# A change to a kernel

A Trainium2 kernel in raw Bass. Each change is traced through the code before it is run; then its result is given, and at the end why.

## The inputs

From the reference program:

~~~python
D_MODEL = 1024
BATCH = 1
SEQ = 512
DEPTH = 2
DEC_BATCH = 8
DEC_SEQ = 4
PAST_LEN = 512
PAGE_SIZE = 128
N_MIXERS = 2
N_CONV_LAYERS = (DEPTH + 1) // 2
N_SB_LAYERS = DEPTH // 2
CONV_WIDTH = 31
N_HEADS = 16
HEAD_DIM = D_MODEL // N_HEADS
Q_BLOCK = 128
N_GROUPS = 4
EXPERTS_PER_GROUP = 8
N_EXPERTS = N_GROUPS * EXPERTS_PER_GROUP
TOP_K_FINE = 2
D_EXPERT = D_MODEL // 4
NORM_EPS = 1e-6
LN_EPS = 1e-5
SB_BIAS_INIT = -6.0
kernel_name = "hybrid_conformer_conv_stickbreaking_hmoe_step"
_drawn_inputs = setup_inputs
def setup_inputs(seed: int = 0) -> dict:
    key = jax.random.key(seed)
    ks = jax.random.split(key, 32)
    f32 = jnp.float32
    def nrm(k, shape, scale):
        return jax.random.normal(k, shape, f32) * scale
    n_pages = PAST_LEN // PAGE_SIZE
    n_used = DEC_BATCH * n_pages
    n_pool = n_used + n_used // 4
    perm = jax.random.permutation(ks[5], n_pool)
    page_table = perm[:n_used].reshape(DEC_BATCH, n_pages).astype(jnp.int32)
    D = D_MODEL
    return {
        "x_prompt": nrm(ks[0], (BATCH, SEQ, D), 1.0),
        "x_sample": nrm(ks[1], (DEC_BATCH, DEC_SEQ, D), 1.0),
        "state_conv": nrm(ks[2], (N_CONV_LAYERS, DEC_BATCH, CONV_WIDTH - 1, D), 1.0),
        "cache_k": nrm(ks[3], (N_SB_LAYERS, n_pool, PAGE_SIZE, N_HEADS, HEAD_DIM), 1.0),
        "cache_v": nrm(ks[4], (N_SB_LAYERS, n_pool, PAGE_SIZE, N_HEADS, HEAD_DIM), 1.0),
        "page_table": page_table,
        "norm_mix": 1.0 + nrm(ks[6], (DEPTH, D), 0.05),
        "norm_ffn": 1.0 + nrm(ks[7], (DEPTH, D), 0.05),
        "norm_final": 1.0 + nrm(ks[8], (D,), 0.05),
        "conv_w_pw1": nrm(ks[9], (N_CONV_LAYERS, D, 2 * D), D ** -0.5),
        "conv_b_pw1": nrm(ks[10], (N_CONV_LAYERS, 2 * D), 0.02),
        "conv_w_dw": nrm(ks[11], (N_CONV_LAYERS, CONV_WIDTH, D), CONV_WIDTH ** -0.5),
        "conv_b_dw": nrm(ks[12], (N_CONV_LAYERS, D), 0.02),
        "conv_ln_g": 1.0 + nrm(ks[13], (N_CONV_LAYERS, D), 0.05),
        "conv_ln_b": nrm(ks[14], (N_CONV_LAYERS, D), 0.02),
        "conv_w_pw2": nrm(ks[15], (N_CONV_LAYERS, D, D), D ** -0.5),
        "conv_b_pw2": nrm(ks[16], (N_CONV_LAYERS, D), 0.02),
        "sb_w_qkv": nrm(ks[17], (N_SB_LAYERS, D, 3 * D), D ** -0.5),
        "sb_w_o": nrm(ks[18], (N_SB_LAYERS, D, D), D ** -0.5),
        "sb_logit_bias": SB_BIAS_INIT + nrm(ks[26], (N_SB_LAYERS, N_HEADS), 0.1),
        "moe_w_coarse": nrm(ks[19], (DEPTH, D, N_GROUPS), D ** -0.5),
        "moe_b_coarse": nrm(ks[20], (DEPTH, N_GROUPS), 0.01),
        "moe_w_fine": nrm(ks[21], (DEPTH, N_GROUPS, D, EXPERTS_PER_GROUP), D ** -0.5),
        "moe_b_fine": nrm(ks[22], (DEPTH, N_GROUPS, EXPERTS_PER_GROUP), 0.01),
        "moe_w_gate": nrm(ks[23], (DEPTH, N_EXPERTS, D, D_EXPERT), D ** -0.5),
        "moe_w_up": nrm(ks[24], (DEPTH, N_EXPERTS, D, D_EXPERT), D ** -0.5),
        "moe_w_down": nrm(ks[25], (DEPTH, N_EXPERTS, D_EXPERT, D), D_EXPERT ** -0.5),
    }
def setup_inputs(seed=0):
    import zlib
    import numpy as np
    out = dict(_drawn_inputs(seed))
    spreads = {}
    factors = {'sb_logit_bias': 31.688,
     'moe_b_coarse': 4.832,
     'moe_b_fine': 3.698,
     'cache_k': 8.0,
     'cache_v': 8.0,
     'sb_w_o': 8.0}
    for name, (base, spread) in spreads.items():
        noise = np.random.default_rng([zlib.crc32(name.encode()), seed]).standard_normal(out[name].shape)
        drawn = base * np.exp(spread * noise) if base else spread * noise
        out[name] = __import__('jax').numpy.asarray(drawn.astype(out[name].dtype))
    for name, factor in factors.items():
        out[name] = (out[name] * factor).astype(out[name].dtype)
    return out
~~~

## The kernel

This version passes the check below. Parts that the changes do not touch are left out, as marked.

~~~python
import concourse.bass as bass
from concourse import mybir
import numpy as np
from contextlib import ExitStack
F32 = mybir.dt.float32
BF16 = mybir.dt.bfloat16
I32 = mybir.dt.int32
U32 = mybir.dt.uint32
ALU = mybir.AluOpType
ACT = mybir.ActivationFunctionType
AX = mybir.AxisListType
P = 128
D = 1024
KT = D // P
SEQ = 512
DB, DS = 8, 4
NS = DB * DS
TOK = SEQ + NS
NB = SEQ // P + 1
ROWS = [P] * (SEQ // P) + [NS]
# ... lines 21 to 23 left out
DIAGS = TAPS_LAST
# ... lines 25 to 30 left out
NG, EPG = 4, 8
NE = NG * EPG
NR = 8 + NE
FE = D // 4
CAP = 64
OVERS = -(-TOK // CAP) - 1
RIN, RDN, EARLY = 7, 5, 5
FAR = 1.0e6
IDLE = 4096.0
NORM_EPS, LN_EPS = 1e-6, 1e-5
NEG = -1.0e30
SOFT = 30.0
V_DW, V_MIX, V_FFN, V_B1, V_BDW, V_LNG, V_LNB, NV = 0, 31, 33, 35, 37, 38, 39, 40
A_HN = 0
A_HT = A_HN + NB * D
A_XS = A_HT + KT * TOK + 32
FG = 2 * KT * FE
FD = FE * D // P
A_FFN = 5120
A_IN = 6080
# ... lines 51 to 56 left out
        self.eng, self.sem, self.n = eng, sem, 0
# ... lines 58 to 63 left out
        self.eng, self.sem, self.it, self.per, self.n = eng, sem, it, per, 0
# ... lines 65 to 69 left out
class Kernel:
    def __init__(self, nc, ctx, dram):
# ... lines 72 to 74 left out
        self.X = self.sb("X", [P, NB, D])
        self.arena = self.sb("arena", [P, A_END])
        self.ident = self.sb("ident", [P, P])
        self.before = self.sb("before", [P, P])
# ... lines 79 to 87 left out
        self.vec = self.sb("vec", [P, KT, NV])
        self.wr = self.sb("wr", [P, 2, KT, NR])
        self.br = self.sb("br", [P, 2, NR])
        self.ss = self.sb("ss", [P, NB])
        self.rstd = self.sb("rstd", [P, NB])
        self.wts = self.sb("wts", [P, NB, 2])
        self.dealt = self.sb("dealt_gain", [P, 2, KT])
        self.over = self.sb("over", [P, 1], I32)
        self.eps = self.sb("eps", [P, 1])
        self.scaled = [self.sb(f"scale_diagonal{v}", [P, P]) for v in range(2)]
        self.lg = self.region(A_LG, NB, NR)
        self.feed = [None, None]
        self.psum = ctx.enter_context(nc.psum_tensor("psum", [P, 8 * 512], F32))
        self.ps = [self.psum[:, 512 * i:512 * i + 512] for i in range(8)]
        self.hn_dram = nc.dram_tensor("rows_in", [TOK, D], F32, kind="Internal").ap()
        self.y_dram = nc.dram_tensor("rows_out", [2 * TOK, D], F32, kind="Internal").ap()
    def sb(self, name, shape, dt=F32):
        return self.ctx.enter_context(self.nc.sbuf_tensor(name, shape, dt))
    def sem(self, name):
        self.sems.append(self.nc.alloc_semaphore(name=name))
        return self.sems[-1]
# ... lines 109 to 114 left out
    def region(self, at, *dims):
        n = 1
        for x in dims:
            n *= x
        assert at + n <= A_END
        v = self.arena[:, at:at + n]
        if len(dims) == 1:
            return v
        names = "abcd"[:len(dims)]
        return v.rearrange(f"p ({' '.join(names)}) -> p {' '.join(names)}", **dict(zip(names[1:], dims[1:])))
    def HN(self):
# ... lines 126 to 136 stand in the diff
        self.s_in = [K.sem(f"ffn{layer}_win{u}") for u in range(RIN)]
        self.s_down = [K.sem(f"ffn{layer}_wdown{u}") for u in range(RDN)]
        self.s_rows = K.sem(f"ffn{layer}_rows_in")
    def into(self, sp, e):
        load_expert_in(self.K, sp, self.layer, e, (e + 1) % RIN, self.s_in[(e + 1) % RIN])
    def down(self, sp, e):
        load_expert_down(self.K, sp, self.layer, e, e % RDN, self.s_down[e % RDN])
    def early(self, sp):
        for e in range(EARLY):
            self.into(sp, e)
    def late(self, sp, free, router):
        self.down(sp, 0)
        self.down(sp, 1)
        self.into(sp, free)
        for e in range(2, RDN):
            self.down(sp, e)
        sp.wait_ge(router.s["sums"], NB)
    def landed_in(self, eng, e):
        eng.wait_ge(self.s_in[(e + 1) % RIN], 32 * (e // RIN + 1))
    def landed_down(self, eng, e):
        eng.wait_ge(self.s_down[e % RDN], 16 * (e // RDN + 1))
ORDER = (0, 1, NB - 1, 2, 3)
LAST = NB - 1
class RouterRows:
    def __init__(self, K, layer, added, added_s, at):
        self.K, self.layer, self.added, self.added_s = K, layer, added, added_s
        self.s = {n: K.sem(f"router{layer}_{n}") for n in ("square", "root", "rs", "hn", "turned", "xt", "xtb", "sums", "lg", "zero")}
        self.XT = [K.region(at + D * v, KT, P) for v in range(2)]
        self.t_ps = K.psum[:, 0:2 * 512].rearrange("p (k t) -> p k t", t=P)
# ... lines 166 to 172 left out
    def act_scaled(self, act, i):
        K, s, b = self.K, self.s, ORDER[i]
        r, HN, a = ROWS[ORDER[i]], self.K.HN(), self.K.nc.scalar
# ... lines 176 to 193 left out
        K, b = self.K, ORDER[i]
# ... lines 195 to 205 left out
        K, b = self.K, ORDER[i]
# ... lines 207 to 219 left out
        K, b = self.K, ORDER[i]
# ... lines 221 to 224 left out
        K, b = self.K, ORDER[i]
# ... lines 226 to 230 left out
        K.nc.vector.scalar_tensor_tensor(out=K.lg[0:r, b, :], in0=self.l_ps[0:r, b, :], scalar=K.rstd[0:r, b:b + 1],
                                         in1=K.br[0:r, self.layer, :], op0=ALU.mult, op1=ALU.add).then_inc(self.s["lg"], 1)
# ... lines 233 to 260 left out
    def dve_program(self, dve, add, add_s):
# ... lines 262 to 277 left out
        add(3, 1)
# ... lines 279 to 326 stand in the diff
    at = K.kv_early + 2 * NPG * D + KT * CW * i if i < 2 else K.kv_late + 2 * NPG * D + KT * CW * (i % 2)
# ... lines 328 to 330 left out
def load_qkv_chunk(K, sp, i):
    part = (1, 2, 0)[i // 4]
    cols = slice(part * D + CW * (i % 4), part * D + CW * (i % 4 + 1))
    sp.dma_start(qkv_chunk_place(K, i), K.d["sb_w_qkv"][0].rearrange("(k p) c -> p k c", p=P)[:, :, cols]).then_inc(qkv_chunk_sem(K, i), 16)
def attention_places(K):
    at = A_XS
    K.QT, K.KTr = K.region(at, KT, TOK), K.region(at + KT * TOK, KT, TOK)
    K.VN = K.HN()
    at += 2 * KT * TOK
    K.a0 = at
    K.kv_early = at + KT * TOK + NB * D + 4 * KT * P
    K.kv_late = at
    K.keys_in = [K.kv_early, K.kv_early + NPG * D]
    K.values_in = [K.kv_late, K.kv_late + NPG * D]
    K.s_qw = [K.nc.alloc_semaphore(name=f"qkv_w{u}") for u in range(4)]
def attention_layout(K):
    K.s_keys = [K.sem(f"pages_keys{v}") for v in range(2)]
    K.s_values = [K.sem(f"pages_values{v}") for v in range(2)]
    K.ptab = K.sb("ptab", [1, DB * NPG], I32)
    K.sbb = K.sb("sbb", [P, NH])
    K.s_small = K.sem("attn_small")
# ... lines 352 to 358 left out
def stage_qkv(K):
    nc, d = K.nc, K.d
    s = {n: K.sem(f"qkv_{n}") for n in ("p0", "p1", "a", "v", "step", "turned", "ra", "rv", "out")}
    HT, VN = K.HT(), K.VN
    KN = K.region(K.kv_early + 2 * NPG * D, NB, D)
    GW = P // 4
# ... lines 365 to 367 left out
    mm = nc.tensor.matmul
# ... lines 369 to 379 left out
    with nc.Block() as block:
        @block.sync
        def _(sp):
# ... lines 383 to 397 left out
            for i in range(7, CHUNKS):
                chunk_used(sp, i - 2)
                load_qkv_chunk(K, sp, i)
                if i == 9:
                    for b, r in enumerate(ROWS):
                        sp.wait_ge(s["ra"], b + 1)
                        sp.wait_ge(s["rv"], b + 1)
                        dst = d["k_rows_p"][0, 0, P * b:P * b + r] if b < NB - 1 else d["k_rows_s"][0].rearrange("s t h c -> (s t) h c")
# ... lines 406 to 490 left out
        def _(act):
            a = nc.scalar
            plain = lambda o, i: a.activation(o, i, ACT.Copy)
            for t in range(KT):
                tile_out(act, 0, t, 0, plain)
            for t in range(STEPS):
                if t % 2 == 0:
                    step_out(act, t, plain, s["a"])
                g = t - AHEAD
                if 0 <= g < GROUPS and g % 2 == 0:
                    rows_out(act, g, plain, s["ra"])
            for t in range(KT):
                tile_out(act, 1, t, 0, lambda o, i: a.activation(o, i, ACT.Copy, scale=DH ** -0.5))
        @block.vector
        def _(dve):
            v = nc.vector
            for t in range(KT):
                tile_out(dve, 0, t, 1, v.tensor_copy)
            for t in range(STEPS):
                if t % 2:
                    step_out(dve, t, v.tensor_copy, s["v"])
                g = t - AHEAD
                if 0 <= g < GROUPS and g % 2:
                    rows_out(dve, g, v.tensor_copy, s["rv"])
            for t in range(KT):
                tile_out(dve, 1, t, 1, lambda o, i: v.tensor_scalar(o, i, DH ** -0.5, None, ALU.mult))
def stage_sample_attention(K):
# ... lines 518 to 524 left out
    PAIRS = DB // 2
    GW = P // 4
# ... lines 527 to 540 left out
    lo, sp_, A = rows(NK), rows(NK), rows(NK)
# ... lines 542 to 555 left out
    mm = nc.tensor.matmul
# ... lines 557 to 568 left out
        def _(sp):
            for p in range(PAIRS):
                if p < PAIRS - 1:
                    sp.wait_ge(s["t"], NCH * p + KT)
                    load_pages(K, sp, 2 * p + 2, K.keys_in[0], "k", K.s_keys[0])
                if p > 0:
                    sp.wait_ge(s["av"], p)
                    for u in range(2):
                        load_pages(K, sp, 2 * p + u, K.values_in[u], "v", K.s_values[u])
                if p < PAIRS - 1:
                    sp.wait_ge(s["t"], NCH * (p + 1))
                    load_pages(K, sp, 2 * p + 3, K.keys_in[1], "k", K.s_keys[1])
        @block.gpsimd
        def _(pool):
            g = nc.gpsimd
            v4 = maskT.rearrange("p s (h t) -> p s h t", t=DS)
            g.memset(maskT, 1.0).then_inc(s["mask"], 1)
            pool.wait_ge(s["mask"], 1)
            g.affine_select(out=v4, in_=v4, compare_op=ALU.is_ge, fill=0.0, base=0,
                            pattern=[[-DS, DB], [0, NH], [0, DS]], channel_multiplier=1).then_inc(s["mask"], 1)
            pool.wait_ge(s["mask"], 2)
            g.affine_select(out=v4, in_=v4, compare_op=ALU.is_gt, fill=0.0, base=0,
                            pattern=[[DS, DB], [0, NH], [1, DS]], channel_multiplier=-1).then_inc(s["mask"], 1)
# ... lines 592 to 675 left out
        def _(act):
            a = nc.scalar
            a.preload_act_table_set("natural_log_exp_and_others")
            def keys(p, first, last):
                keys_out(act, lambda o, i: a.activation(o, i, ACT.Copy), True, p, first, last)
            keys(0, 0, NCH)
            for p in range(PAIRS):
                more = p + 1 < PAIRS
                act.wait_ge(s["c"], p + 1)
                a.activation(lo, lo, ACT.Exp).then_inc(s["e"], 1)
                act.wait_ge(s["e"], p + 1)
                a.activation(lo, lo, ACT.Ln, bias=1.0).then_inc(s["l"], 1)
                if more:
                    keys(p + 1, 0, 6)
                act.wait_ge(s["tt"], p + 1)
                a.activation(A, A, ACT.Exp).then_inc(s["ea"], 1)
                if more:
                    keys(p + 1, 6, 8)
                act.wait_ge(s["atr"], p + 1)
                if p > 0:
                    act.wait_ge(s["av"], p)
                a.activation(AT[:, 0:NPG, :], K.ps[7].rearrange("p (g r) -> p g r", r=P), ACT.Copy)
                a.activation(AT[0:NS, NPG, :], ATn, ACT.Copy).then_inc(s["at"], 1)
                if more:
                    keys(p + 1, 8, NCH)
# ... lines 701 to 769 left out
def stage_prompt_attention(K):
# ... lines 771 to 779 left out
    NC = SEQ + 2 * YW
# ... lines 781 to 783 left out
    A = [K.region(at + v * NC, NC) for v in range(3)]; at += 3 * NC
    swap = K.region(at, KT, 2, HQ); at += KT * 2 * HQ
    assert at <= K.kv_early
    K.wo = K.region(A_W2, KT, D)
    K.s_wo = K.sem("wo")
# ... lines 789 to 791 left out
    mm = nc.tensor.matmul
    X = lambda t: t[:, 0:SEQ]
    Y = lambda t: t[:, SEQ:NC].rearrange("p (i q) -> p i q", i=2)
# ... lines 795 to 798 left out
    with nc.Block() as block:
        @block.sync
        def _(sp):
            for m in range(1, KT):
                for q in range(2):
                    for i in range(2):
                        sp.dma_start(swap[64 - 64 * q:128 - 64 * q, m, i, :], both[i][64 * q:64 * q + 64, m, HQ:SEQ]).then_inc(s_swap[m - 1], 16)
                if m == 2:
                    sp.dma_start(K.wo, d["sb_w_o"][0].rearrange("(k p) c -> p k c", p=P)).then_inc(K.s_wo, 16)
# ... lines 808 to 893 left out
        def _(dve):
            vec = nc.vector
# ... lines 896 to 921 left out
        def _(pool):
            def below(x, n):
                return nc.gpsimd.affine_select(out=x, in_=x, compare_op=ALU.is_gt, fill=0.0, base=0,
                                               pattern=[[0, n], [1, P]] if n > 1 else [[1, P]], channel_multiplier=-1)
            def diagonals_y(t):
                below(diag2(t), 2)
                return below(Y(t)[:, 1, HQ:YW], 1)
            def diagonal_x(t):
                return below(t[:, 0:P], 1)
            for e in range(NH):
                pool.wait_ge(s["my"], e + 1)
                diagonals_y(sp_[e % 2]).then_inc(s["smy"], 1)
                if e >= 1:
                    pool.wait_ge(s["eay"], e)
                    diagonals_y(A[(e - 1) % 3]).then_inc(s["amy"], 1)
                    pool.wait_ge(s["eax"], e)
                    diagonal_x(A[(e - 1) % 3]).then_inc(s["amx"], 1)
                pool.wait_ge(s["mx"], e + 1)
                diagonal_x(sp_[e % 2]).then_inc(s["smx"], 1)
            pool.wait_ge(s["eay"], NH)
            diagonals_y(A[(NH - 1) % 3]).then_inc(s["amy"], 1)
            pool.wait_ge(s["eax"], NH)
            diagonal_x(A[(NH - 1) % 3]).then_inc(s["amx"], 1)
def stage_project(K):
    nc = K.nc
    s = {n: K.sem(f"wo_{n}") for n in ("y", "ys", "added", "added_s")}
    K.feed[1] = Feed(K, 1)
    OT, GW = K.HT(), P // 4
    rows = RouterRows(K, 1, s["added"], s["added_s"], A_IN + 6 * FG)
    with nc.Block() as block:
        @block.sync
        def _(sp):
            K.feed[1].early(sp)
            sp.wait_ge(s["y"], 8)
            sp.wait_ge(s["ys"], 1)
            K.feed[1].late(sp, 6, rows)
        @block.gpsimd
        def _(pool):
            nc.gpsimd.memset(K.lg[:, NB - 1, :], 0.0).then_inc(rows.s["zero"], 1)
        @block.tensor
        def _(pe):
            def y(b, n, k0, k1):
                i = 2 * b + n
                if k0 == 0 and i >= 4:
                    pe.wait_ge(s["added"], i - 3)
                for k in range(k0, k1):
                    last = nc.tensor.matmul(K.ps[4 + i % 4][:], OT[:, k, b * P:(b + 1) * P], K.wo[:, k, n * 512:(n + 1) * 512],
                                            start=(k == 0), stop=(k == KT - 1))
                if k1 == KT:
                    last.then_inc(s["y"], 1)
            def ys():
                for k in range(KT):
                    for j in range(4):
                        last = nc.tensor.matmul(K.ps[2][GW * j:GW * (j + 1), 0:2 * P], OT[:, k, SEQ:TOK], K.wo[:, k, 2 * P * j:2 * P * (j + 1)],
                                                start=(k == 0), stop=(k == KT - 1))
                last.then_inc(s["ys"], 1)
            rows.pe_program(pe, y, ys)
        @block.scalar
        def _(act):
            nc.scalar.preload_act_table_set("sqrt_and_others")
            rows.act_program(act)
        @block.vector
        def _(dve):
            def add(b, n):
                i = 2 * b + n
                dve.wait_ge(s["y"], i + 1)
                x = K.X[:, b, n * 512:(n + 1) * 512]
                nc.vector.tensor_tensor(x, x, K.ps[4 + i % 4][:], ALU.add).then_inc(s["added"], 1)
            def add_s():
                dve.wait_ge(s["ys"], 1)
                for j in range(4):
                    x = K.X[0:NS, 4, 2 * P * j:2 * P * (j + 1)]
# ... lines 994 to 1026 stand in the diff
    K.w2 = K.region(A_W2, KT, D)
    K.s_cw = [K.sem(f"conv_w{u}") for u in range(3)]
    K.s_hist, K.s_w2, K.s_b2 = K.sem("conv_hist"), K.sem("conv_w_pw2"), K.sem("conv_b_pw2")
    K.b2 = K.region(27792, D)
    K.s_br = K.sem("setup_br")
# ... lines 1032 to 1035 left out
def stage_conv(K):
    nc, d = K.nc, K.d
    conv_places(K)
    n0 = {n: K.sem(f"norm_mix0_{n}") for n in ("square", "root", "rs", "diag", "turned", "out")}
    s_vec, s_c, s_t, s_t2, s_v = (K.sem(f"setup_{n}") for n in ("vec", "const", "turn", "vec_out", "out"))
    s_x = [K.sem(f"setup_x{b}") for b in range(NB)]
    s_pool, s_low, s_place = K.sem("setup_pool"), K.sem("setup_low"), K.sem("setup_place")
    K.feed[0] = Feed(K, 0)
# ... lines 1044 to 1047 left out
    HT = K.HT()
    GW = P // 4
# ... lines 1050 to 1055 left out
    diag = [K.region(at + v * DIAGS * P, DIAGS, P) for v in range(2)]; at += 2 * DIAGS * P
    assert at <= 19600
    tail = K.region(A_IN, 2, D)
    rows, low, place = K.region(A_W2, D), K.region(A_W2 + D, 2), K.region(A_W2 + D + 2, 2, NB, 2)
# ... lines 1060 to 1069 left out
    vec = K.vec
    NHR = DB // 2 * HIST
    ntaps = [TAPS_PE] * (KT - 1) + [TAPS_LAST]
    mm = nc.tensor.matmul
# ... lines 1074 to 1081 left out
    router = RouterRows(K, 0, s["added"], s["added_s"], A_IN + 2 * D)
    with nc.Block() as block:
        @block.sync
        def _(sp):
# ... lines 1086 to 1116 left out
            sp.wait_ge(s["halves"], KT)
            sp.wait_ge(s["bias"], 1)
            K.feed[0].early(sp)
            sp.wait_ge(s_out, 16 * (1 + DB))
            sp.wait_ge(s["y"], 8)
            sp.wait_ge(s["ys"], 1)
            K.feed[0].late(sp, 5, router)
        @block.gpsimd
        def _(pool):
            chain = Chain(pool, s_pool)
            nc.gpsimd.memset(K.ident[:], 0.0)
# ... lines 1128 to 1321 left out
        def _(dve):
# ... lines 1323 to 1344 left out
                v.tensor_scalar(K.scaled[b % 2][0:r, 0:r], K.ident[0:r, 0:r], K.rstd[0:r, b:b + 1], None, ALU.mult).then_inc(n0["diag"], 1)
# ... lines 1346 to 1415 left out
                v.tensor_tensor(C[:, ct, :, 0:P], acc[0].rearrange("p (g t) -> p g t", t=P), acc[1].rearrange("p (g t) -> p g t", t=P), ALU.add).then_inc(s["halves"], 1)
# ... lines 1417 to 1420 left out
            mean, rstd = mr[:, 0, :], mr[:, 1, :]
# ... lines 1422 to 1439 left out
                v.tensor_tensor(c, c, spread(g, 1), ALU.mult).then_inc(s["scaled"], 1)
# ... lines 1441 to 1445 left out
                v.tensor_tensor(x, x, K.ps[4 + i % 4][:], ALU.add).then_inc(s["added"], 1)
# ... lines 1447 to 1455 left out
def down_place(K, u):
    return K.region(A_DOWN + u * FD, FE // P, D)
def load_expert_in(K, sp, layer, e, u, sem):
    into = in_place(K, u)
    for m, name in enumerate(("moe_w_gate", "moe_w_up")):
        sp.dma_start(into[:, m], K.d[name][layer, e].rearrange("(p k) f -> p k f", p=P)).then_inc(sem, 16)
def load_expert_down(K, sp, layer, e, u, sem):
    sp.dma_start(down_place(K, u), K.d["moe_w_down"][layer, e].rearrange("(p j) c -> p j c", p=P)).then_inc(sem, 16)
def stage_ffn(K, layer):
    nc, d = K.nc, K.d
    L = f"ffn{layer}_"
    NJ = FE // P
    PAIRS = NE // 2
# ... lines 1469 to 1475 stand in the diff
    s_gather, s_gather1, s_store = K.sem(f"{L}gather"), K.sem(f"{L}gather_pair1"), K.sem(f"{L}store")
    s_back = [K.sem(f"{L}back{b}") for b in range(NB)]
    at = [A_HN]
    def small(*dims):
# ... lines 1480 to 1484 left out
    gs, h, hT = (small(NJ, P) for _ in range(3))
# ... lines 1486 to 1500 left out
    idx = small(PAIRS + 1, 2).bitcast(I32)
# ... lines 1502 to 1505 left out
    xt_ps = K.psum[:, 6 * 512:8 * 512].rearrange("p (k t) -> p k t", t=P)
    mm = nc.tensor.matmul
    reg = lambda eng, ap, hi: eng.value_load(ap, min_val=0, max_val=hi)
    half = (slice(0, CAP), slice(CAP, 2 * CAP))
    flat = lambda t: t.rearrange("p (j t) -> p j t", t=P)
    hflat = h.rearrange("p j f -> p (j f)")
# ... lines 1512 to 1518 stand in the diff
                last = mm(ix_ps, oh[0:r, 2 * b + j, :], K.hl[0:r, b, j, :], start=(b == 0 and j == 0), stop=(b == NB - 1 and j == 1))
        return last
    def rows_turned(xr):
        for k in range(KT):
            last = nc.tensor.transpose(xt_ps[:, k, :], xr[:, k::KT], K.ident[:])
# ... lines 1524 to 1533 left out
    def down(ws):
        for n in range(2):
            for j in range(NJ):
                for q, w in enumerate(ws):
                    last = mm(K.ps[4 + n][half[q], :], hT[:, j, half[q]], w[:, j, n * 512:(n + 1) * 512], start=(j == 0), stop=(j == NJ - 1))
        return last
# ... lines 1540 to 1543 left out
    def fetch(xr, g):
        return nc.gpsimd.indirect_dma_start(xr, None, K.hn_dram, bass.IndirectOffsetOnAxis(ap=idx[:, g, 0:1], axis=0), bounds_check=TOK - 1, oob_is_err=False)
    def send(y, g):
        return nc.gpsimd.indirect_dma_start(K.y_dram, bass.IndirectOffsetOnAxis(ap=idx[:, g, 1:2], axis=0), y, None, bounds_check=2 * TOK - 1, oob_is_err=False)
    with nc.Block() as block:
        @block.sync
        def _(sp):
            sp.wait_ge(s_gather, 16)
            feed.into(sp, 6 - layer)
            for n in range(1, PAIRS):
                for e in (2 * n + RIN - 2, 2 * n + RIN - 1):
                    if e < NE:
                        sp.wait_ge(s["gu"], n)
                        feed.into(sp, e)
                for e in (2 * n + RDN - 4, 2 * n + RDN - 3):
# ... lines 1559 to 1564 stand in the diff
            with sp.If(flag > 0):
                with sp.Fori(1, 1 + OVERS) as c:
                    with sp.Fori(0, PAIRS) as g:
                        n = PAIRS * c + g - PAIRS
                        sp.wait_ge(o["y"], n + 1)
# ... lines 1570 to 1582 stand in the diff
            for b in range(NB):
                for b2 in range(b + 1):
                    r = ROWS[b2]
                    mm(ranks[:, b, :], (K.before16 if b2 == b else K.ones16)[0:r, :], mm16[0:r, b2, :], start=(b2 == 0), stop=(b2 == b))
# ... lines 1587 to 1589 left out
            def slots(g):
                pe.wait_ge(s["oh"], g + 1)
# ... lines 1592 to 1632 left out
            with pe.If(flag > 0):
# ... lines 1634 to 1636 left out
                pe.sem_inc(o["idx"], 1)
                with pe.Fori(0, OVERS * PAIRS) as n:
# ... lines 1639 to 1643 left out
                    rows_turned(XR).then_inc(o["xt"], 1)
                    pe.wait_ge(o["xe"], n + 1)
                    pe.wait_ge(o["w"], 96 * n + 96)
                    K.settle(pe)
                    gate_up(K.ps[0], [in_place(K, u) for u in range(2)], XE).then_inc(o["gu"], 1)
                    pe.wait_ge(o["h"], n + 1)
                    K.settle(pe)
                    hidden_turned().then_inc(o["ht"], 1)
# ... lines 1652 to 1657 stand in the diff
            nc.gpsimd.memset(XR, 0.0).then_inc(s["clear"], 1)
            nc.gpsimd.memset(yo, 0.0).then_inc(s["clear"], 1)
            pool.wait_ge(s["clear"], 2)
            def gather(g):
                pool.wait_ge(s["ix"], g + 1)
# ... lines 1663 to 1665 left out
                if g == 2:
                    pool.wait_ge(s["xt"], 1)
                elif g >= 3:
                    pool.wait_ge(s["xt"], g)
# ... lines 1670 to 1672 left out
            for g in range(PAIRS):
                if g + 3 < PAIRS:
                    gather(g + 3)
# ... lines 1676 to 1685 stand in the diff
                    K.settle(pool)
                    fetch(XR, PAIRS).then_inc(o["gather"], 16)
                    pool.wait_ge(o["ya"], n + 1)
                    pool.wait_ge(o["yv"], n + 1)
                    K.settle(pool)
# ... lines 1691 to 1697 stand in the diff
            act.wait_ge(s["exp"], 1)
            a.activation(ex, ex, ACT.Exp).then_inc(s["exps"], 1)
            a.preload_act_table_set("silu_and_others")
            def result(g):
                act.wait_ge(s["y"], g + 1)
                if g >= 1:
                    act.wait_ge(s_store, 16 * g)
                a.activation(yo[:, 0:512], K.ps[4][:], ACT.Copy).then_inc(s["ya"], 1)
# ... lines 1706 to 1713 left out
            act.wait_ge(s["late"], 1)
            flag = reg(act, K.over[0:1, 0:1], 1)
            with act.If(flag > 0):
                with act.Fori(0, OVERS * PAIRS) as n:
                    act.wait_ge(o["gu"], n + 1)
                    K.settle(act)
                    a.activation(gs, flat(K.ps[0][:, 0:FE]), ACT.Silu).then_inc(o["silu"], 1)
                    act.wait_ge(o["y"], n + 2)
# ... lines 1722 to 1728 stand in the diff
            v = nc.vector
# ... lines 1730 to 1773 left out
                v.tensor_tensor(XE[:, 4:KT], xt_ps[:, 4:KT], vgain[:, 4:KT], ALU.mult).then_inc(s["xe"], 1)
# ... lines 1775 to 1785 left out
                v.tensor_copy(K.over[:], mx).then_inc(s["late"], 1)
# ... lines 1787 to 1790 left out
                v.tensor_copy(yo[:, 512:D], K.ps[5][:]).then_inc(s["yv"], 1)
# ... lines 1792 to 1810 left out
                v.tensor_copy(hT, flat(K.ps[2][:, 0:FE])).then_inc(s["hT"], 1)
# ... lines 1812 to 1817 left out
            with dve.If(flag > 0):
                dve.wait_ge(s_store, 16 * PAIRS)
                with dve.Fori(0, OVERS) as c:
# ... lines 1821 to 1829 left out
                    with dve.Fori(0, PAIRS) as g:
# ... lines 1831 to 1844 left out
                        v.tensor_tensor(XE[:, 4:KT], xt_ps[:, 4:KT], vgain[:, 4:KT], ALU.mult).then_inc(o["xe"], 1)
                        dve.wait_ge(o["silu"], n + 1)
                        K.settle(dve)
                        v.tensor_tensor(h, gs, flat(K.ps[0][:, FE:2 * FE]), ALU.mult).then_inc(o["h"], 1)
                        dve.wait_ge(o["ht"], n + 1)
                        K.settle(dve)
                        v.tensor_copy(hT, flat(K.ps[2][:, 0:FE])).then_inc(o["hT"], 1)
                        dve.wait_ge(o["y"], n + 2)
# ... lines 1853 to 1864 stand in the diff
        for st in stages(K):
            st()
def program(K):
    return [
        lambda: attention_places(K),
        lambda: stage_conv(K),
# ... lines 1871 to 1884 stand in the diff
          "sb_w_qkv", "sb_w_o", "sb_logit_bias", "moe_w_coarse", "moe_b_coarse", "moe_w_fine", "moe_b_fine",
          "moe_w_gate", "moe_w_up", "moe_w_down"]
OUTPUTS = {
    "y_prompt": (1, SEQ, D), "y_sample": (DB, DS, D), "conv_state_p": (1, 1, HIST, D), "conv_state_s": (1, DB, HIST, D),
# ... lines 1889 to 1906 left out
~~~

## The check

Each version is built for the chip and then run in the instruction-level simulator with its race detector on. The run must end, and the outputs must be finite and agree with the reference within bounds. A version can fail by a data race, a semaphore race, a deadlock, NaN or inf, wrong values, a read of memory that it has not written, or a refusal by the build. The simulator fills memory that was never written with NaN and refuses most reads of bytes that still belong to an earlier tile.

## Change 1, to the kernel above

~~~diff
--- before.py
+++ after.py
@@ -126,11 +126,6 @@
         return self.region(A_HN, NB, D)
     def HT(self):
         return self.region(A_HT, KT, TOK)
-def square_sums(K, act, sem, per_block, scratch):
-    for b, r in enumerate(ROWS):
-        if per_block:
-            act.wait_ge(sem, per_block * (b + 1))
-        K.nc.scalar.activation(scratch[b][0:r], K.X[0:r, b, :], ACT.Square, accum_out=K.ss[0:r, b:b + 1])
 class Feed:
     def __init__(self, K, layer):
         self.K, self.layer = K, layer
@@ -279,48 +274,6 @@
         self.dve_turned_late(dve)
         self.dve_root(dve, LAST)
         self.dve_logits(dve, LAST)
-def stage_norm(K, tag, gain_row):
-    nc = K.nc
-    s_ms, s_rt, s_rs, s_hn, s_t, s_e = (
-        K.sem(f"{tag}_{n}") for n in ("mean", "root", "rstd", "scaled", "turned", "out"))
-    HN, HT = K.HN(), K.HT()
-    small = K.ps[7][:, 0:KT * NS].rearrange("p (k t) -> p k t", k=KT)
-    with nc.Block() as block:
-        @block.scalar
-        def _(act):
-            act.wait_ge(s_ms, 1)
-            nc.scalar.activation(K.rstd[:], K.ss[:], ACT.Sqrt).then_inc(s_rt, 1)
-            act.wait_ge(s_rs, 1)
-            for b in (1, 3):
-                nc.scalar.activation(HN[:, b, :], K.X[:, b, :], ACT.Copy, scale=K.rstd[:, b:b + 1]).then_inc(s_hn, 1)
-            for k in range(1, KT, 2):
-                act.wait_ge(s_t, k + 1)
-                nc.scalar.activation(HT[:, k, 0:SEQ], K.ps[k % 6][:], ACT.Copy, scale=K.vec[:, k, gain_row:gain_row + 1]).then_inc(s_e, 1)
-        @block.vector
-        def _(dve):
-            nc.vector.tensor_scalar(K.ss[:], K.ss[:], 1.0 / D, NORM_EPS, ALU.mult, ALU.add).then_inc(s_ms, 1)
-            dve.wait_ge(s_rt, 1)
-            nc.vector.reciprocal(K.rstd[:], K.rstd[:]).then_inc(s_rs, 1)
-            dve.wait_ge(s_rs, 1)
-            for b in (0, 2, 4):
-                r = ROWS[b]
-                nc.vector.tensor_scalar(HN[0:r, b, :], K.X[0:r, b, :], K.rstd[0:r, b:b + 1], None, ALU.mult).then_inc(s_hn, 1)
-            for k in range(0, KT, 2):
-                dve.wait_ge(s_t, k + 1)
-                nc.vector.tensor_scalar(HT[:, k, 0:SEQ], K.ps[k % 6][:], K.vec[:, k, gain_row:gain_row + 1], None, ALU.mult).then_inc(s_e, 1)
-            dve.wait_ge(s_t, KT)
-            nc.vector.tensor_tensor(HT[:, :, SEQ:TOK], small, K.vec[:, :, gain_row:gain_row + 1].to_broadcast([P, KT, NS]), ALU.mult)
-        @block.tensor
-        def _(pe):
-            pe.wait_ge(s_hn, NB)
-            for k in range(KT):
-                if k >= 6:
-                    pe.wait_ge(s_e, KT - 2)
-                cols = slice(k * P, (k + 1) * P)
-                nc.tensor.transpose(small[:, k, :], HN[0:NS, NB - 1, cols], K.ident[0:NS, 0:NS])
-                for b in range(4):
-                    last = nc.tensor.transpose(K.ps[k % 6][:, b * P:(b + 1) * P], HN[:, b, cols], K.ident[:])
-                last.then_inc(s_t, 1)
 CW = 2 * P
 CHUNKS = 3 * D // CW
 def qkv_chunk_place(K, i):
@@ -994,33 +947,6 @@
                     last = nc.vector.tensor_tensor(x, x, K.ps[2][GW * j:GW * (j + 1), 0:2 * P], ALU.add)
                 last.then_inc(s["added_s"], 1)
             rows.dve_program(dve, add, add_s)
-def stage_final(K):
-    nc, d = K.nc, K.d
-    s = {n: K.sem(f"final_{n}") for n in ("g", "ms", "root", "rstd", "y", "out")}
-    Y, g = K.HN(), K.region(A_HT, D)
-    with nc.Block() as block:
-        @block.sync
-        def _(sp):
-            sp.dma_start(g, d["norm_final"].partition_broadcast(P)).then_inc(s["g"], 16)
-            for b, r in enumerate(ROWS):
-                sp.wait_ge(s["y"], b + 1)
-                dst = d["y_prompt"][0, b * P:(b + 1) * P, :] if b < NB - 1 else d["y_sample"].rearrange("s t c -> (s t) c")
-                sp.dma_start(dst, Y[0:r, b, :]).then_inc(s["out"], 16)
-            sp.wait_ge(s["out"], 16 * NB)
-        @block.scalar
-        def _(act):
-            act.wait_ge(s["ms"], 1)
-            nc.scalar.activation(K.rstd[:], K.ss[:], ACT.Sqrt).then_inc(s["root"], 1)
-        @block.vector
-        def _(dve):
-            nc.vector.tensor_scalar(K.ss[:], K.ss[:], 1.0 / D, NORM_EPS, ALU.mult, ALU.add).then_inc(s["ms"], 1)
-            dve.wait_ge(s["root"], 1)
-            nc.vector.reciprocal(K.rstd[:], K.rstd[:]).then_inc(s["rstd"], 1)
-            dve.wait_ge(s["rstd"], 1)
-            dve.wait_ge(s["g"], 16)
-            for b, r in enumerate(ROWS):
-                nc.vector.scalar_tensor_tensor(out=Y[0:r, b, :], in0=K.X[0:r, b, :], scalar=K.rstd[0:r, b:b + 1], in1=g[0:r],
-                                               op0=ALU.mult, op1=ALU.mult).then_inc(s["y"], 1)
 def conv_places(K):
     K.c_w = [K.region(19600 + u * 2 * KT * P, KT, 2, P) for u in range(3)]
     K.c_hist = K.region(25744, 2, D)
@@ -1469,7 +1395,8 @@
     HN, HT = K.HN(), K.HT()
     s = {n: K.sem(L + n) for n in (
         "member", "rank", "exp", "exps", "chain", "clear", "late",
-        "oh", "idx", "ix", "xt", "xe", "gu", "silu", "h", "ht", "hT", "y", "ya", "yv", "all", "added")}
+        "oh", "idx", "ix", "xt", "xe", "gu", "silu", "h", "ht", "hT", "y", "ya", "yv")}
+    t = {n: K.sem(L + "tail_" + n) for n in ("gain", "added", "added_s", "square", "square_s", "root", "root_s", "rs", "rs_s", "diag", "turned", "out_s", "row", "row_s", "stored")}
     o = {n: K.sem(L + "over_" + n) for n in ("oh", "idx", "ix", "gather", "xt", "xe", "gu", "silu", "h", "ht", "hT", "y", "ya", "yv", "store", "sent", "w", "chain")}
     feed = K.feed[layer]
     s_rows = feed.s_rows
@@ -1512,7 +1439,12 @@
     vgain = K.dealt[:, layer, :].unsqueeze(2).to_broadcast([P, KT, P])
     w_in = lambda e: in_place(K, (e + 1) % RIN)
     w_down = lambda e: down_place(K, e % RDN)
-    Y = [K.region(A_IN + 5 * FG + 2 * D * b, 2, D) for b in range(4)] + [K.region(A_IN, 2, D)]
+    Y = [K.region(A_IN + 5 * FG + 2 * D * b, 2, D) for b in range(4)] + [K.region(A_IN + FG, 2, D)]
+    final_gain = K.region(A_IN + 3 * FG, D)
+    squares = [K.region(A_HN + D * b, D) for b in range(NB)]
+    halves = [K.psum[:, 2048 * i:2048 * i + 2048].rearrange("p (k t) -> p k t", t=2 * P) for i in range(2)]
+    small_t = K.ps[7][:, 256:256 + KT * NS].rearrange("p (k t) -> p k t", t=NS)
+    mix = V_MIX + 1
     def which_slots(oh):
         for b, r in enumerate(ROWS):
             for j in range(2):
@@ -1559,6 +1491,9 @@
                     if n >= 2 and e < NE:
                         sp.wait_ge(s["y"], n - 1)
                         feed.down(sp, e)
+            if layer == 1:
+                sp.wait_ge(s["gu"], PAIRS - 2)
+                sp.dma_start(final_gain, d["norm_final"].partition_broadcast(P)).then_inc(t["gain"], 16)
             sp.wait_ge(s["late"], 1)
             sp.wait_ge(s["y"], PAIRS)
             flag = reg(sp, K.over[0:1, 0:1], 1)
@@ -1570,13 +1505,23 @@
                         for u in range(2):
                             load_expert_in(K, sp, layer, 2 * g + u, u, o["w"])
                             load_expert_down(K, sp, layer, 2 * g + u, u, o["w"])
-            sp.wait_ge(s["all"], 1)
-            for b, r in enumerate(ROWS):
-                for j in range(2):
-                    sp.dma_start(Y[b][0:r, j, :], K.y_dram[TOK * j + P * b:TOK * j + P * b + r]).then_inc(s_back[b], 16)
+                sp.wait_ge(o["sent"], 1 + OVERS * PAIRS)
+            sp.wait_ge(s_store, 16 * PAIRS)
+            for b in (LAST, 0, 1, 2, 3):
+                rows = K.y_dram.rearrange("(j t) c -> t j c", t=TOK)[P * b:P * b + ROWS[b]]
+                sp.dma_start(Y[b][0:ROWS[b]], rows).then_inc(s_back[b], 16)
             if layer == 0:
                 load_qkv_chunk(K, sp, 0)
                 load_qkv_chunk(K, sp, 1)
+            else:
+                for b in (0, 1, LAST, 2, 3):
+                    if b == LAST:
+                        sp.wait_ge(t["row_s"], 1)
+                        sp.dma_start(d["y_sample"].rearrange("s t c -> (s t) c"), Y[b][0:NS, 0, :]).then_inc(t["stored"], 16)
+                    else:
+                        sp.wait_ge(t["row"], b + 1)
+                        sp.dma_start(d["y_prompt"][0, b * P:(b + 1) * P, :], Y[b][:, 0, :]).then_inc(t["stored"], 16)
+                sp.wait_ge(t["stored"], 16 * NB)
         @block.tensor
         def _(pe):
             pe.wait_ge(s["member"], 1)
@@ -1652,6 +1597,16 @@
                     pe.wait_ge(o["hT"], n + 1)
                     K.settle(pe)
                     down([down_place(K, u) for u in range(2)]).then_inc(o["y"], 1)
+            if layer == 0:
+                for i, b in enumerate((0, 1, LAST, 2, 3)):
+                    r = ROWS[b]
+                    pe.wait_ge(t["diag"], i + 1)
+                    if b == 2:
+                        pe.wait_ge(t["out_s"], 1)
+                    into = small_t if b == LAST else halves[b // 2][:, :, P * (b % 2):P * (b % 2 + 1)]
+                    for k in range(KT):
+                        last = mm(into[:, k, :], K.X[0:r, b, k * P:(k + 1) * P], K.scaled[i % 2][0:r, 0:r], start=True, stop=True)
+                    last.then_inc(t["turned"], 1)
         @block.gpsimd
         def _(pool):
             pool.wait_ge(s_rows, 16 * NB)
@@ -1676,10 +1631,10 @@
                 pool.wait_ge(s["ya"], g + 1)
                 pool.wait_ge(s["yv"], g + 1)
                 send(yo, g).then_inc(s_store, 16)
-            pool.wait_ge(s_store, 16 * PAIRS)
             pool.wait_ge(s["late"], 1)
             flag = reg(pool, K.over[0:1, 0:1], 1)
             with pool.If(flag > 0):
+                pool.wait_ge(s_store, 16 * PAIRS)
                 pool.sem_inc(o["sent"], 1)
                 with pool.Fori(0, OVERS * PAIRS) as n:
                     pool.wait_ge(o["ix"], n + 1)
@@ -1691,7 +1646,15 @@
                     send(yo, PAIRS).then_inc(o["store"], 16)
                     pool.wait_ge(o["store"], 16 * n + 16)
                     pool.sem_inc(o["sent"], 1)
-            pool.sem_inc(s["all"], 1)
+            pool.wait_ge(s_back[LAST], 16)
+            x = K.X[0:NS, LAST, :]
+            for j in range(2):
+                nc.gpsimd.scalar_tensor_tensor(out=x, in0=Y[LAST][0:NS, j, :], scalar=K.wts[0:NS, LAST, j:j + 1], in1=x, op0=ALU.mult, op1=ALU.add).then_inc(t["added_s"], 1)
+                pool.wait_ge(t["added_s"], j + 1)
+            if layer == 1:
+                pool.wait_ge(t["rs_s"], 1)
+                pool.wait_ge(t["gain"], 16)
+                nc.gpsimd.scalar_tensor_tensor(out=Y[LAST][0:NS, 0, :], in0=x, scalar=K.rstd[0:NS, LAST:NB], in1=final_gain[0:NS], op0=ALU.mult, op1=ALU.mult).then_inc(t["row_s"], 1)
         @block.scalar
         def _(act):
             a = nc.scalar
@@ -1722,7 +1685,30 @@
                     act.wait_ge(o["sent"], n + 1)
                     K.settle(act)
                     a.activation(yo[:, 0:512], K.ps[4][:], ACT.Copy).then_inc(o["ya"], 1)
-            square_sums(K, act, s["added"], 2, [K.region(A_HN + D * b, D) for b in range(NB)])
+            a.preload_act_table_set("sqrt_and_others")
+            def squared(b):
+                act.wait_ge(t["added"], 2 * b + 2)
+                a.activation(squares[b], K.X[:, b, :], ACT.Square, accum_out=K.ss[:, b:b + 1]).then_inc(t["square"], 1)
+                act.wait_ge(t["square"], b + 1)
+                a.activation(K.rstd[:, b:b + 1], K.ss[:, b:b + 1], ACT.Sqrt, bias=K.eps[:], scale=1.0 / D).then_inc(t["root"], 1)
+            def squared_s():
+                act.wait_ge(t["added_s"], 2)
+                a.activation(squares[LAST][0:NS], K.X[0:NS, LAST, :], ACT.Square, accum_out=K.ss[0:NS, LAST:NB]).then_inc(t["square_s"], 1)
+                act.wait_ge(t["square_s"], 1)
+                a.activation(K.rstd[0:NS, LAST:NB], K.ss[0:NS, LAST:NB], ACT.Sqrt, bias=K.eps[0:NS], scale=1.0 / D).then_inc(t["root_s"], 1)
+            def half_out(i):
+                act.wait_ge(t["turned"], 5 if i else 2)
+                for k in range(KT // 2):
+                    a.activation(HT[:, k, 2 * P * i:2 * P * (i + 1)], halves[i][:, k, :], ACT.Copy, scale=K.vec[:, k, mix:mix + 1])
+            squared(0)
+            squared(1)
+            squared_s()
+            squared(2)
+            if layer == 0:
+                half_out(0)
+            squared(3)
+            if layer == 0:
+                half_out(1)
         @block.vector
         def _(dve):
             do = Chain(dve, s["chain"])
@@ -1853,12 +1839,66 @@
                         dve.wait_ge(o["sent"], n + 1)
                         K.settle(dve)
                         v.tensor_copy(yo[:, 512:D], K.ps[5][:]).then_inc(o["yv"], 1)
-            for b, r in enumerate(ROWS):
-                dve.wait_ge(s_back[b], 32)
-                x = K.X[0:r, b, :]
+            def added(b):
+                dve.wait_ge(s_back[b], 16)
+                x = K.X[:, b, :]
                 for j in range(2):
-                    v.scalar_tensor_tensor(out=x, in0=Y[b][0:r, j, :], scalar=K.wts[0:r, b, j:j + 1], in1=x, op0=ALU.mult, op1=ALU.add).then_inc(s["added"], 1)
-                    dve.wait_ge(s["added"], 2 * b + j + 1)
+                    v.scalar_tensor_tensor(out=x, in0=Y[b][:, j, :], scalar=K.wts[:, b, j:j + 1], in1=x, op0=ALU.mult, op1=ALU.add).then_inc(t["added"], 1)
+                    dve.wait_ge(t["added"], 2 * b + j + 1)
+            def root(b):
+                dve.wait_ge(t["root"], b + 1)
+                v.reciprocal(K.rstd[:, b:b + 1], K.rstd[:, b:b + 1]).then_inc(t["rs"], 1)
+                dve.wait_ge(t["rs"], b + 1)
+            def root_s():
+                dve.wait_ge(t["root_s"], 1)
+                v.reciprocal(K.rstd[0:NS, LAST:NB], K.rstd[0:NS, LAST:NB]).then_inc(t["rs_s"], 1)
+                dve.wait_ge(t["rs_s"], 1)
+            def diagonal(i, b):
+                if i >= 2:
+                    dve.wait_ge(t["turned"], i - 1)
+                r = ROWS[b]
+                v.tensor_scalar(K.scaled[i % 2][0:r, 0:r], K.ident[0:r, 0:r], K.rstd[0:r, b:b + 1], None, ALU.mult).then_inc(t["diag"], 1)
+            def half_out(i):
+                dve.wait_ge(t["turned"], 5 if i else 2)
+                for k in (4, 6):
+                    v.tensor_tensor(HT[:, k:k + 2, 2 * P * i:2 * P * (i + 1)], halves[i][:, k:k + 2, :], K.vec[:, k:k + 2, mix:mix + 1].to_broadcast([P, 2, 2 * P]), ALU.mult)
+            def row_out(b):
+                if b == 0:
+                    dve.wait_ge(t["gain"], 16)
+                v.scalar_tensor_tensor(out=Y[b][:, 0, :], in0=K.X[:, b, :], scalar=K.rstd[:, b:b + 1], in1=final_gain, op0=ALU.mult, op1=ALU.mult).then_inc(t["row"], 1)
+            if layer == 0:
+                added(0)
+                added(1)
+                root(0)
+                diagonal(0, 0)
+                added(2)
+                root(1)
+                diagonal(1, 1)
+                root_s()
+                diagonal(2, LAST)
+                added(3)
+                dve.wait_ge(t["turned"], 3)
+                v.tensor_tensor(HT[:, :, SEQ:TOK], small_t, K.vec[:, :, mix:mix + 1].to_broadcast([P, KT, NS]), ALU.mult).then_inc(t["out_s"], 1)
+                root(2)
+                diagonal(3, 2)
+                half_out(0)
+                root(3)
+                diagonal(4, 3)
+                half_out(1)
+            else:
+                added(0)
+                added(1)
+                root(0)
+                row_out(0)
+                added(2)
+                root(1)
+                row_out(1)
+                root_s()
+                added(3)
+                root(2)
+                row_out(2)
+                root(3)
+                row_out(3)
 def build(nc, dram, stages):
     with ExitStack() as ctx:
         K = Kernel(nc, ctx, dram)
@@ -1871,14 +1911,12 @@
         lambda: stage_ffn(K, 0),
         K.recycle,
         lambda: attention_layout(K),
-        lambda: stage_norm(K, "mix1", V_MIX + 1),
         lambda: stage_qkv(K),
         lambda: stage_sample_attention(K),
         lambda: stage_prompt_attention(K),
         K.recycle,
         lambda: stage_project(K),
         lambda: stage_ffn(K, 1),
-        lambda: stage_final(K),
     ]
 INPUTS = ["x_prompt", "x_sample", "state_conv", "cache_k", "cache_v", "page_table", "norm_mix", "norm_ffn", "norm_final",
           "conv_w_pw1", "conv_b_pw1", "conv_w_dw", "conv_b_dw", "conv_ln_g", "conv_ln_b", "conv_w_pw2", "conv_b_pw2",
~~~

### Trace

**Step 1. Hunks in order.**
- `square_sums`, `stage_norm` and `stage_final` go, with their calls and semaphores.
- In `stage_ffn`, `"all"` and `"added"` leave `s`; a dictionary `t` of tail semaphores appears.
- `Y[LAST]` moves from `A_IN` to `A_IN + FG`. New views: `final_gain` at `A_IN + 3 * FG`, `squares` at `A_HN`, `halves` over all eight PSUM banks, `small_t` in bank 7.
- Sync: loads `final_gain` in layer 1 after `gu`, waits `o["sent"]` and `s_store`, reads `Y` with one DMA per block, stores the outputs.
- Tensor: layer 0 turns X through `K.scaled` diagonals.
- Pool: adds the sample block; its `s_store` wait moves inside the If; `s["all"]` goes.
- Scalar: squares, roots, `half_out`. Vector: adds, reciprocals, diagonals, row outputs.

**Step 2. Removed waits.** `s["all"]` ordered the row-back DMAs behind all stores. Sync now waits `s["y"] >= PAIRS`, then `s_store >= 16 * PAIRS` = 256. In the overflow branch it waits `o["sent"] >= 1 + OVERS * PAIRS`: OVERS = ceil(544/64) - 1 = 8, so 129. Pool gives one increment on entry and one per trip over 128 trips, each after `o["store"]` has arrived: 129. The counts agree, and the stores precede the read of `y_dram`.

**Step 3. Row-back counts.** `s_back[b]` now gets one DMA of 16, and both `added` and Pool wait 16. The view `(j t) c -> t j c` sliced by rows gives [r, 2, D], matching `Y[b][0:r]`. Closed.

**Step 4. Squares over the small buffers.** `small` starts at `A_HN`, so gs, h, hT and idx may lie under `squares`. Scalar writes after `t["added"]`, which follows `s_back[0]`, which follows `s_store`. Every send had finished reading idx and yo, and `y` had reached 16, so the last read of hT was done. Ordered.

**Step 5. PSUM in layer 0.** `halves[0]` is banks 0 to 3 and `halves[1]` is banks 4 to 7, with two 256-column planes per bank. Could Scalar and Vector meet in a bank? Scalar's k = 0..3 takes the first two banks of a half, Vector's k = 4..7 the other two; the banks are disjoint. `small_t` is bank 7, columns 256 to 511. Tensor at b == 2, the first write into `halves[1]`, waits `out_s`, so Vector's read of `small_t` is over. Each matmul's start=True clears bits and not data, as the Trainium skill's PSUM page states, and no sum spans two matmuls here. No fault.

**Step 6. Diagonals.** For i = 2, Vector waits `turned >= 1` before rewriting `scaled[0]`; i = 3 waits 2, i = 4 waits 3. Tensor's order 0, 1, LAST, 2, 3 matches Vector's `diagonal` order. `half_out(0)` waits 2 and `half_out(1)` waits 5. Scalar runs `squared(2)` before `half_out(0)` and `squared(3)` before `half_out(1)`, so `root(2)` and `root(3)` are fed; no cycle appears.

**Step 7. Pool operands.** `scalar_tensor_tensor` on Pool reads X, Y, `wts`, `rstd` and the gain, all in SBUF, so the skill's ban on PSUM for this engine is respected. Each add is followed by a wait on `t["added_s"]`. Scalar's sample square waits 2, and `row_s` waits `rs_s` and `gain`.

**Step 8. Arena offsets.** A_HT = 5 * 1024 = 5120, and HT ends at 5120 + 8 * 544 = 9472. FG = 2 * 8 * 256 = 4096. `Y[LAST]` is 6080 + 4096 = 10176 to 12224, clear of HT, which Vector and Scalar now write in the same stage. `Y[0..3]` fill 26560 to 34752, slots 5 and 6. All are read back after `y` reaches 16, so the weights there are finished with. `final_gain` is 6080 + 12288 = 18368 to 19392, at the start of location 3.

**Step 9. Is location 3 free when the gain is loaded?** Expert e goes to slot `(e + 1) % RIN` with RIN = 7, read through `w_in = lambda e: in_place(K, (e + 1) % RIN)`. The last experts are 27 → 0, 28 → 1, 29 → 2, 30 → 3, 31 → 4. Slot 3's occupants are 2, 9, 16, 23 and 30, and expert 30 belongs to pair 15.

Sync runs n = 1 with experts 7 and 8 and n = 2 with 9 and 10. At n = 12 it waits `gu >= 12` and loads 29 and 30, so 30 enters slot 3. At n = 13 it loads 31; n = 14 and 15 load only down weights, the last wait being `s["y"] >= 14`. Then comes `sp.wait_ge(s["gu"], PAIRS - 2)`, which is 14: gate and up products of pairs 0 to 13 are finished. Pairs 14 and 15 are not covered, and pair 15 still reads expert 30 from slot 3.

**Step 10. Does `in_place` put slot 3 there?** Its body is left out. The layer 0 router's scratch at `A_IN + 2 * D` must avoid the slots loaded before it ends, which leave out slot 0; layer 1's at `A_IN + 6 * FG` goes with slot 6 being loaded later. Both fit slot u at `A_IN + u * FG`. Even a permuted interior gives little shelter: of slots 1 to 5, four hold experts 28 to 31.

**Step 11. Could `y >= 14` order it?** That covers `down` of pairs up to 13. It would help only if Tensor issued gate and up of pair 15 before `down` of pair 13, two pairs ahead. The main Tensor loop is left out. The printed feeding waits, `gu >= n` for expert 2n + 6, do not require such a lead. The printed lines give no edge from pair 15's reads to this DMA. The gain's write to 1024 floats per partition, the start of expert 30's gate matrix, is unordered with the matmuls reading it.

**Step 12. Rest of layer 1.** `row_out` rewrites `Y[b][:, 0]` after both adds have read it, and stores wait `row` and `row_s`. `stored` reaches 80 = 16 * NB. Nothing further.

**Step 13. Weighing.** The tail's own ordering closes. The gain load does not: it overwrites live weights of expert 30 with only pair 13 awaited. The race detector would meet the unordered write and read before the wrong values are compared, so a data race is forecast. The residual doubt is the unseen Tensor loop and `in_place`.

Verdict before the run: it fails with a data race (chance of passing: 14 in 100).

### Result

The version was refused by the build.

~~~text
ValueError: I-3380: Engine Pool is invalid for TensorScalarPtr instruction. Must be DVE. A scalar_tensor_tensor runs only on the Vector engine (DVE), and the compiler refuses the program. Use nc.vector.scalar_tensor_tensor
  line 1906, in build: st()
  line 1911, in <lambda>: lambda: stage_ffn(K, 0),
  line 1610, in stage_ffn: @block.gpsimd
  line 1652, in _: nc.gpsimd.scalar_tensor_tensor(out=x, in0=Y[LAST][0:NS, j, :], scalar=K.wts[0:NS, LAST, j:j + 1], in1=x, op0=ALU.mult, op1=ALU.add).then_inc(t["added_s"], 1)
~~~

## Trying a fix

The build refuses the instruction at line 1652: `nc.gpsimd.scalar_tensor_tensor` puts a TensorScalarPtr on Pool, and the message says that only DVE takes it. The change moved the two sample adds there. Step 7 of the trace checked memory and waits, not whether Pool has the instruction. The layer 1 product counted by `t["row_s"]` is the same slip, unreported because the build stops at the first. This repair supplies these three operations on Vector with their counts: `added_s` 2, `row_s` 1. Vector already held the old sample adds and still makes `rs_s`, so Pool's waits become program order plus the existing waits. The refusal also hides step 9: the gain load awaits `gu` 14, while pair 15 reads expert 30 in location 3. That wait becomes `PAIRS`.

~~~diff
--- before.py
+++ after.py
@@ -1493,5 +1493,5 @@
                         feed.down(sp, e)
             if layer == 1:
-                sp.wait_ge(s["gu"], PAIRS - 2)
+                sp.wait_ge(s["gu"], PAIRS)
                 sp.dma_start(final_gain, d["norm_final"].partition_broadcast(P)).then_inc(t["gain"], 16)
             sp.wait_ge(s["late"], 1)
@@ -1647,13 +1647,4 @@
                     pool.wait_ge(o["store"], 16 * n + 16)
                     pool.sem_inc(o["sent"], 1)
-            pool.wait_ge(s_back[LAST], 16)
-            x = K.X[0:NS, LAST, :]
-            for j in range(2):
-                nc.gpsimd.scalar_tensor_tensor(out=x, in0=Y[LAST][0:NS, j, :], scalar=K.wts[0:NS, LAST, j:j + 1], in1=x, op0=ALU.mult, op1=ALU.add).then_inc(t["added_s"], 1)
-                pool.wait_ge(t["added_s"], j + 1)
-            if layer == 1:
-                pool.wait_ge(t["rs_s"], 1)
-                pool.wait_ge(t["gain"], 16)
-                nc.gpsimd.scalar_tensor_tensor(out=Y[LAST][0:NS, 0, :], in0=x, scalar=K.rstd[0:NS, LAST:NB], in1=final_gain[0:NS], op0=ALU.mult, op1=ALU.mult).then_inc(t["row_s"], 1)
         @block.scalar
         def _(act):
@@ -1846,4 +1837,10 @@
                     v.scalar_tensor_tensor(out=x, in0=Y[b][:, j, :], scalar=K.wts[:, b, j:j + 1], in1=x, op0=ALU.mult, op1=ALU.add).then_inc(t["added"], 1)
                     dve.wait_ge(t["added"], 2 * b + j + 1)
+            def added_s():
+                dve.wait_ge(s_back[LAST], 16)
+                x = K.X[0:NS, LAST, :]
+                for j in range(2):
+                    v.scalar_tensor_tensor(out=x, in0=Y[LAST][0:NS, j, :], scalar=K.wts[0:NS, LAST, j:j + 1], in1=x, op0=ALU.mult, op1=ALU.add).then_inc(t["added_s"], 1)
+                    dve.wait_ge(t["added_s"], j + 1)
             def root(b):
                 dve.wait_ge(t["root"], b + 1)
@@ -1867,4 +1864,5 @@
                     dve.wait_ge(t["gain"], 16)
                 v.scalar_tensor_tensor(out=Y[b][:, 0, :], in0=K.X[:, b, :], scalar=K.rstd[:, b:b + 1], in1=final_gain, op0=ALU.mult, op1=ALU.mult).then_inc(t["row"], 1)
+            added_s()
             if layer == 0:
                 added(0)
@@ -1895,4 +1893,5 @@
                 row_out(1)
                 root_s()
+                v.scalar_tensor_tensor(out=Y[LAST][0:NS, 0, :], in0=K.X[0:NS, LAST, :], scalar=K.rstd[0:NS, LAST:NB], in1=final_gain[0:NS], op0=ALU.mult, op1=ALU.mult).then_inc(t["row_s"], 1)
                 added(3)
                 root(2)
~~~

All three operations now use the engine that the message demands. `added_s()` comes first on Vector, as the LAST block is read back first, so Scalar's `squared_s` is fed before Vector reaches `root_s`. `row_out(0)` has already waited for the gain before the sample row. Every weight load of the main loop is issued before Sync waits for `gu` 16, so that wait adds no cycle. The doubt is a fault in left-out lines or in arena overlaps that the refusal hid. Chance of passing: 82 in 100.

The patched version passed the check.

The run confirms that the refusal is gone and that the check finds no fault in the patched version, which was not run on a chip. The patch cures the fault for the check and gives up the sample block's overlap on Pool. The text before the patch states as fact that pair 15 reads expert 30 in location 3, a guess at the left-out `in_place` and Tensor loop. No run tested the `gu` hunk alone, so its need is unproven.

## Why change 1 failed

The rule that decides comes from the message: the instruction that a `scalar_tensor_tensor` becomes belongs to the Vector engine, whatever the memory of its operands and whatever its waits. Before the change this rule was kept: `stage_ffn` added all five blocks, the sample block too, in its Vector program, and `stage_final` formed its output rows with `nc.vector.scalar_tensor_tensor`.

On a chip. The build refuses this version, so no program exists and nothing reaches a chip.

The trace in hindsight. Step 7 went wrong. It listed "`scalar_tensor_tensor` on Pool", tested that the operands lie in SBUF and that the waits are in place, and never asked whether Pool has the instruction. The message settles that. Step 13 then ranked only a simulator fault, while a refusal by the build comes before any simulation.

The suspicion of steps 9 to 11 concerns a second fault, which no run showed: the failing version was never simulated, and the patched version had already widened the wait to `PAIRS`. Its arithmetic holds: with `RIN` 7 the slot of expert 30 is 31 % 7 = 3, and a `gu` of 14 covers pairs 0 to 13. That slot 3 lies under `final_gain`, and that nothing else orders pair 15's reads before the load, rests on the left-out body of `in_place` and the left-out Tensor loop. It is likely, not proven.

To carry over. When work moves to Pool, check for each instruction that Pool can issue it, before its operands and waits.
